# A change to a kernel

A Trainium2 kernel in raw Bass. Each change is traced through the code before it is run; then its result is given, and at the end why.

## The inputs

From the reference program:

~~~python
D_MODEL = 1024
BATCH = 1
SEQ = 128
DEPTH = 2
DEC_BATCH = 1
DEC_SEQ = 256
PAST_LEN = 128
GRID_W = 64
EPS = 1e-6
CONV_CH = 512
CONV_WIDTH = 31
N_Q_HEADS = 8
N_KV_HEADS = 2
Q_PER_KV = N_Q_HEADS // N_KV_HEADS
HEAD_DIM = 128
Q_BLOCK = 128
ROPE_THETA = 10000.0
ATTN_WIDTH = N_Q_HEADS * HEAD_DIM
KV_WIDTH = N_KV_HEADS * HEAD_DIM
IN0_WIDTH = 2 * CONV_CH + ATTN_WIDTH + 2 * KV_WIDTH
OUT0_WIDTH = CONV_CH + ATTN_WIDTH
SPLIT0 = [CONV_CH, 2 * CONV_CH, 2 * CONV_CH + ATTN_WIDTH, 2 * CONV_CH + ATTN_WIDTH + KV_WIDTH]
RET_HEADS = 8
RET_DK = 128
RET_DV = 256
RET_CHUNK = 128
RET_QK_WIDTH = RET_HEADS * RET_DK
RET_V_WIDTH = RET_HEADS * RET_DV
IN1_WIDTH = 2 * RET_QK_WIDTH + 3 * RET_V_WIDTH
SPLIT1 = [RET_QK_WIDTH, 2 * RET_QK_WIDTH, 2 * RET_QK_WIDTH + RET_V_WIDTH, 2 * RET_QK_WIDTH + 2 * RET_V_WIDTH]
N_GROUPS = 4
EXPERTS_PER_GROUP = 4
N_EXPERTS = N_GROUPS * EXPERTS_PER_GROUP
EXPERT_FF = 512
TOP_K = 2
~~~

The reference program's inputs, by name, type and shape:

~~~text
x_prompt: float32 [1, 128, 1024]
x_sample: float32 [1, 256, 1024]
cache_k0: float32 [1, 2, 128, 128]
cache_v0: float32 [1, 2, 128, 128]
state_ret_fwd1: float32 [1, 8, 128, 256]
state_ret_bwd1: float32 [1, 8, 128, 256]
c: float32 [1, 1024]
c_ctx: float32 [1024]
norm_mix_g0: float32 [1024]
mod_w0: float32 [1024, 6144]
mod_b0: float32 [6144]
in_w0: float32 [1024, 2560]
conv_w0: float32 [31, 512]
conv_b0: float32 [512]
conv_norm_g0: float32 [512]
conv_norm_b0: float32 [512]
q_norm_g0: float32 [128]
k_norm_g0: float32 [128]
out_w0: float32 [1536, 1024]
norm_ffn_g0: float32 [1024]
moe_grp_w0: float32 [1024, 4]
moe_grp_b0: float32 [4]
moe_rtr_w0: float32 [4, 1024, 4]
moe_rtr_b0: float32 [4, 4]
moe_w_gate0: float32 [16, 1024, 512]
moe_w_up0: float32 [16, 1024, 512]
moe_w_down0: float32 [16, 512, 1024]
norm_mix_g1: float32 [1024]
mod_w1: float32 [1024, 6144]
mod_b1: float32 [6144]
in_w1: float32 [1024, 8192]
ret_decay_fwd1: float32 [8]
ret_decay_bwd1: float32 [8]
out_w1: float32 [2048, 1024]
norm_ffn_g1: float32 [1024]
moe_grp_w1: float32 [1024, 4]
moe_grp_b1: float32 [4]
moe_rtr_w1: float32 [4, 1024, 4]
moe_rtr_b1: float32 [4, 4]
moe_w_gate1: float32 [16, 1024, 512]
moe_w_up1: float32 [16, 1024, 512]
moe_w_down1: float32 [16, 512, 1024]
final_norm_g: float32 [1024]
~~~

## The kernel

This version passes the check below. Parts that the changes do not touch are left out, as marked.

~~~python
from contextlib import ExitStack
import numpy as np
import concourse.bass as bass
from concourse import mybir
F32 = mybir.dt.float32
I32 = mybir.dt.int32
U32 = mybir.dt.uint32
ALU = mybir.AluOpType
ACT = mybir.ActivationFunctionType
AX = mybir.AxisListType.X
P = 128
D = 1024
KD = D // P
TT = 3
NT = TT * P
SLOT = 4096
NRING = 6
NSLOT = 8
# ... lines 19 to 23 left out
MODW, MODS = 2048, 4
# ... lines 25 to 33 left out
NG, EG, NE = 4, 4, 16
PAIRS = NE // 2
FF = 512
CAP = 64
OVC = CAP // 2
OVS = (NT - CAP) // OVC
MORE = 10
DIRECT = PAIRS - 2
# ... lines 42 to 74 left out
RET = plan_retention()
# ... lines 76 to 79 left out
def plan_taps():
    left, order, prior = {}, [], None
    for n in range(3 * TAPS):
# ... lines 83 to 86 left out
        order.append((b, left[b]))
        left[b] += 1
        prior = b
    return order
# ... lines 91 to 102 stand in the diff
            STREAM.append((kind, layer, c))
            PLACE.append(slots[i % len(slots)])
# ... lines 105 to 109 left out
    done = {key: max(n for n, k in enumerate(use) if k == key) for key in first}
    held = [None] * 5
    for key in first:
# ... lines 113 to 119 stand in the diff
        if key and key not in seen:
# ... lines 121 to 127 stand in the diff
BEFORE = [max([j for j in range(i) if PLACE[j] == PLACE[i]], default=None) for i in range(len(STREAM))]
JOBS = {}
# ... lines 130 to 145 left out
STEPS = ((5, 4, 1), (9, 4, 5))
# ... lines 147 to 155 left out
PAIR_NO = {st: n for n, st in enumerate(STEPS1)}
# ... lines 157 to 165 left out
UNTIL = {e: n for n, e in enumerate(SHARED)}
# ... lines 167 to 172 left out
def backbone_kernel(nc, x_in, cst, par, fgain, cache_k, cache_v, st_in, mod_w, in_w, out_w, w_gate,
                    w_up, w_down, y_out, new_k, new_v, st_out):
    with ExitStack() as ctx:
        def sb(name, shape, dt=F32):
            return ctx.enter_context(nc.sbuf_tensor(name, shape, dt))[:]
        def sem(name):
            return ctx.enter_context(nc.semaphore(name))
# ... lines 180 to 183 left out
        gate_row = sb("gate_row", [P, 2, D])
        C = sb("C", [P, C_ALL])
        V = sb("V", [P, V_ALL])
        cond = sb("cond", [P, KD, 32])
        modc = sb("modc", [P, 2, 48, 2])
        gain = sb("gain", [P, 4, KD, 2])
        stat = sb("stat", [P, 64])
        counts = sb("counts", [P, PAIRS], I32)
        idx = sb("idx", [P, PAIRS], U32)
        idx2 = sb("idx2", [P, 2, TT], U32)
        brow = sb("brow", [P, PAIRS], I32)
        AREA = LOW + 2 * SLOT
        area = sb("area", [P, AREA])
        ident, ones = C[:, C_ID:C_ID + P], C[:, C_ONE:C_ONE + P]
# ... lines 198 to 204 stand in the diff
            o = LOW + (i - NRING) * SLOT
            return area[:, o:o + SLOT]
# ... lines 207 to 223 left out
        h, G, hid, hidT = m(TT, D), m(2, D), m(FF), m(4, P)
# ... lines 225 to 229 left out
        xn = h
        parts = ysb[:, 0:NT].rearrange("p (a b) -> p a b", a=TT)
        diag_f = G.rearrange("p a b -> p (a b)").rearrange("p (c k j) -> p c k j", c=2, k=KD)
        hc = cutter((hT.rearrange("p a b -> p (a b)"), KD * NT))
        gT, gT_ov, y_ov = hc(KD, P), hc(KD, P), hc(D)
        over = y_ov[:, 0:TT * NE * OVS].rearrange("p (a b) -> p a b", b=OVS)
        more = y_ov[:, 512:512 + PAIRS * OVS].rearrange("p (a b) -> p a b", b=OVS)
        tri = y_ov[:, 640:640 + PAIRS * PAIRS].rearrange("p (a b) -> p a b", b=PAIRS)
        gT_few = gT_ov.rearrange("p a b -> p (a b)")[:, NT:NT + KD * UROWS].rearrange("p (a b) -> p a b", a=KD)
        selT = gT_ov.rearrange("p a b -> p (a b)")[:, 0:NT].rearrange("p (a b) -> p a b", a=TT)
# ... lines 240 to 246 stand in the diff
        vv = a0(4, KH, HD)
        kT = a0(KH, 4, P)
        kc = a0(KH, HD)
        qT, ctap = a0(QH, NT), a0(2, CVN)
        oT = slot(5)[:, 0:QH * NT].rearrange("p (a b) -> p a b", a=QH)
        diag_0 = slot(5)[:, 0:2 * D].rearrange("p (c k j) -> p c k j", c=2, k=KD)
        tm = tmp2.rearrange("p a b c -> p (a b c)")
        squares = slot(5)[:, 2 * D:2 * D + 4 * HD]
        qk_cos, qk_sin = (slot(5)[:, 3 * D + 512 * i:3 * D + 512 * i + 512].rearrange("p (a t n) -> p a t n", a=2, t=2)
                          for i in range(2))
        sig = tm[:, 0:CB * NT].rearrange("p (a b) -> p a b", a=CB)
# ... lines 258 to 269 left out
        v1.append(s7(TT, 512))
# ... lines 271 to 274 left out
        sg1.append(a1(2, TT, 512))
        mixT, mix, stout, rtmp = a1(4, NT), a1(TT, DV), a1(2, DV), a1(2, 512)
        qtok = yr.rearrange("p a b c -> p a (b c)")
        smask_v = smask.rearrange("p a b c -> p (a b c)").rearrange("p (a b) -> p a b", a=TT)
# ... lines 279 to 285 stand in the diff
            "sumsq", "rms", "xn_ready", "xnT_mm", "hT_dve", "hT_act", "x_ready"))
        diag_ready, gate_mm, gate_copied, proj_mm, out_slot, out_mm, out_add = map(sem, (
            "diag_ready", "gate_mm", "gate_copied", "proj_mm", "out_slot", "out_mm", "out_add"))
        sig_done, glu_done, qk_copied, qk_sq, qk_rms, qk_ready, qkT_mm, qkT_copied = map(sem, (
            "sig_done", "glu_done", "qk_copied", "qk_sq", "qk_rms", "qk_ready", "qkT_mm", "qkT_copied"))
        s_mm, s_max, exp_done, pr_ready, prT_mm, prT_copied, o_mm, o_copied, kv_out = map(sem, (
            "s_mm", "s_max", "exp_done", "pr_ready", "prT_mm", "prT_copied", "o_mm", "o_copied", "kv_out"))
        pad_zero, conv_pool, conv_dve, ln_mm, ln_var, ln_std, z_ready, zT_mm, aT_ready = map(sem, (
            "pad_zero", "conv_pool", "conv_dve", "ln_mm", "ln_var", "ln_std", "z_ready", "zT_mm", "aT_ready"))
        router_part, router_copied = sem("router_part"), sem("router_copied")
        router_mm, route_d, route_e, mem_ready, rank_mm, counts_ready, hback_mm, h_copied = map(sem, (
            "router_mm", "route_d", "route_e", "mem_ready", "rank_mm", "counts_ready", "hback_mm", "h_copied"))
        sel_ready, idx_mm, idx_ready, h_stored, gath_mm, gath_copied, egate_mm, eup_mm, silu_done, hid_ready = map(sem, (
            "sel_ready", "idx_mm", "idx_ready", "h_stored", "gath_mm", "gath_copied", "egate_mm", "eup_mm", "silu_done",
            "hid_ready"))
        hidT_mm, hidT_copied, down_mm, y_copied, pair_stored, rows_ready, y1_scaled = map(sem, (
            "hidT_mm", "hidT_copied", "down_mm", "y_copied", "pair_stored", "rows_ready", "y1_scaled"))
        early_ready = sem("early_ready")
        qk_inv = sem("qk_inv")
        hsum_ready, term_ready, prod_mm, sums_done = map(sem, ("hsum_ready", "term_ready", "prod_mm", "sums_done"))
        prod_copied = sem("prod_copied")
        yd_filled, combined, selw_ready, selT_mm, selT_copied, y_gated, scat_mm, x_added = map(sem, (
            "yd_filled", "combined", "selw_ready", "selT_mm", "selT_copied", "y_gated", "scat_mm", "x_added"))
        g_loaded = [sem("g_loaded0"), sem("g_loaded1")]
        y1_back, y2_back = ([sem(f"y{i}_back{t}") for t in range(TT)] for i in (1, 2))
        expert_free = [sem("gate_free"), sem("up_free"), sem("down_free")]
        ov_pe, ov_act, ov_dve, ov_key, ov_stored = map(sem, ("ov_pe", "ov_act", "ov_dve", "ov_key", "ov_stored"))
        ov_picks = sem("ov_picks")
        dec_ready, mask_exp, mask_ready, job_copied, rope_done, turn_mm, turn_copied = map(sem, (
            "dec_ready", "mask_exp", "mask_ready", "job_copied", "rope_done", "turn_mm", "turn_copied"))
        kd_ready, rA_mm, smask_ready, st1_ready, rB_mm, yr_ready, yr_sq, yr_rms, mix_ready = map(sem, (
            "kd_ready", "rA_mm", "smask_ready", "st1_ready", "rB_mm", "yr_ready", "yr_sq", "yr_rms", "mix_ready"))
        mixT_mm, mixT_copied, stout_ready, state_out = map(sem, ("mixT_mm", "mixT_copied", "stout_ready", "state_out"))
        st_loaded = [sem("st_loaded0"), sem("st_loaded1")]
        y_ready, y_stored, fg_loaded = sem("y_ready"), sem("y_stored"), sem("fg_loaded")
        dve_chain, pool_chain = sem("dve_chain"), sem("pool_chain")
        def target(step):
            part = int(step[1])
            dst = sg1[part % 2][:, "fb".index(step[0]), :, :] if step[0] in "fb" else {
                "q": qtok, "k": ktok, "v": v1[part % 2]}[step[0]]
            return dst.rearrange("p a b -> p (a b)")
        def need(eng, s, value):
            if not isinstance(value, int) or value > 0:
                eng.wait_ge(s, value)
        def cols(t):
            return slice(t * P, (t + 1) * P)
# ... lines 332 to 338 stand in the diff
            return slot(PLACE[i]).rearrange("p (k n) -> p k n", n=MODW if kind == "mod" else D if wide else 512)
        def released(eng, i):
            kind, l, c = STREAM[i]
            if kind == "mod":
                eng.wait_ge(mod_mm, 12 * l + c + 1)
            elif kind == "in":
                eng.wait_ge(proj_mm, JOBS[(l, c, CB - 1 if l == 0 and c < 2 else TT - 1)])
            elif kind == "out" and l == 0:
                s = [1, 2, 0].index(c)
                eng.wait_ge(out_slot if s < 2 else out_mm, s + 1 if s < 2 else 6)
            elif kind == "out":
                eng.wait_ge(out_mm, 6 + OUT_NO[("out", c, 5)])
            else:
                eng.wait_ge(expert_free[c % 6 // 2], PAIRS * l + c // 6 + 1)
        block = ctx.enter_context(nc.Block())
        @block.sync
        def _(sp):
            def fill(i, src):
                sp.dma_start(slot(PLACE[i]), src).then_inc(ring_loaded[PLACE[i]], 16)
# ... lines 358 to 360 left out
            def expert(l, c):
                return (w_gate, w_up, w_down)[c % 6 // 2][l][c // 6 * 2 + c % 2]
            def kept(l, k):
                if l == 0 and k == 5:
                    sp.wait_ge(out_slot, 2)
                elif l == 0 and k > 5:
                    sp.wait_ge(o_mm, 2 * TT)
                    sp.wait_ge(kv_out, 64)
                    sp.wait_ge(conv_pool, 1)
                elif l == 1 and k == SUMS:
                    sp.wait_ge(proj_mm, LAST_JOB)
                    sp.wait_ge(sums_done, 6 * len(STEPS1) - 4)
                elif l == 1 and k == 4:
                    sp.wait_ge(mix_ready, 6)
                    sp.wait_ge(rB_mm, TT * 6)
                elif l == 1 and k == 6:
                    sp.wait_ge(rA_mm, 3 * RH)
                    sp.wait_ge(smask_ready, RH)
                    sp.wait_ge(kd_ready, RH)
                elif l == 1 and k > 4:
                    sp.wait_ge(rB_mm, TT * RH)
                    sp.wait_ge(yr_sq, RH)
            sp.dma_start(V[:, :], par).then_inc(par_loaded, 16)
            sp.dma_start(C[:, :], cst).then_inc(par_loaded, 16)
            for i, (kind, l, c) in enumerate(STREAM):
                if i == 2:
                    for t in range(TT):
                        sp.dma_start(x[:, t, :], x_in[t * P:(t + 1) * P, :]).then_inc(x_loaded[t], 16)
                if kind != "moe":
# ... lines 390 to 392 left out
                    elif kind == "in":
                        src = in_w[l][c if l == 0 else STEP_CHUNK[c[0]] + int(c[1])]
                    else:
                        src = out_w[l][c]
                    if PLACE[i] == TERMS and l == 1 and kind == "out":
# ... lines 398 to 404 stand in the diff
            sp.wait_ge(expert_free[2], 2 * PAIRS - 1)
            sp.dma_start(fg, fgain).then_inc(fg_loaded, 16)
            for t in range(TT):
                sp.wait_ge(y_ready, t + 1)
                sp.dma_start(y_out[t * P:(t + 1) * P, :], h[:, t, :]).then_inc(y_stored, 16)
            sp.wait_ge(y_stored, 16 * TT)
        @block.tensor
        def _(pe):
# ... lines 413 to 419 left out
            def modulation(l, chunks):
                for c in chunks:
                    g, part = 3 * l + c // MODS, c % MODS
# ... lines 423 to 436 left out
            def norm_turn(s):
                if s == 1:
                    pe.wait_ge(x_ready, TT)
# ... lines 440 to 582 left out
            def experts(l):
# ... lines 584 to 612 left out
                pe.wait_ge(h_copied, 6 * l + 6)
                base = PAIRS * l
# ... lines 615 to 621 stand in the diff
                        mm = pe.matmul(PS[:, 7, p:p + 1], sel_ov[:, t, :], C[:, C_TOK + t:C_TOK + t + 1],
                                       start=t == 0, stop=t == TT - 1)
                    mm.then_inc(idx_mm, 1)
                def turn_tokens(p):
                    pe.wait_ge(g_loaded[p - DIRECT], 16 * (l + 1))
                    for half in range(2):
                        for i in range(4):
                            k = 4 * half + i
                            mm = pe.transpose(PS[:, 2 + half, i * P:(i + 1) * P], G[:, p - DIRECT, k * P:(k + 1) * P], ident)
                        mm.then_inc(gath_mm, 1)
                def up(j, g, W):
# ... lines 633 to 639 stand in the diff
                        mm = pe.transpose(PS[:, 4, i * P:(i + 1) * P], hid[:, i * P:(i + 1) * P], ident)
                    return mm
                def down(half, W):
# ... lines 643 to 649 stand in the diff
                        k = 4 * half + i
                        for t in range(TT):
# ... lines 652 to 662 left out
                def up_few(j, W):
                    for k in range(KD):
                        for half in range(2):
# ... lines 666 to 672 stand in the diff
                        for half in range(2):
# ... lines 674 to 680 stand in the diff
                    for k in range(KD):
                        for t in range(TT):
                            mm = pe.matmul(PS[:, 2, k * UROWS:(k + 1) * UROWS], h[:, t, k * P:(k + 1) * P],
                                           sel_ov[:, t, 0:UROWS], start=t == 0, stop=t == TT - 1)
                    mm.then_inc(ov_pe, 1)
                    pe.wait_ge(ov_act, b + 1)
                    if p >= DIRECT:
                        pe.wait_ge(x_added, 6 * (2 * l + p - DIRECT) + 6)
                    up_few(0, W[0:2]).then_inc(ov_pe, 1)
                    up_few(1, W[2:4]).then_inc(ov_pe, 1)
                    if p >= DIRECT:
                        pe.wait_ge(ov_dve, c + 1)
                        turn_picks(sel_ov).then_inc(ov_pe, 1)
                    pe.wait_ge(ov_dve, c + (1 if p < DIRECT else 2))
                    for i in range(2):
                        mm = pe.transpose(PS[:, 4, i * P:(i + 1) * P], hid[:, i * P:(i + 1) * P], ident)
                    mm.then_inc(ov_pe, 1)
                    pe.wait_ge(ov_act, b + 3)
                    down_few(W[4:6]).then_inc(ov_pe, 1)
                    if p >= DIRECT:
                        for t, bank in FEW_BACK:
                            pe.wait_ge(ov_dve, c + (3 if t else 4))
# ... lines 703 to 706 left out
                            if t:
                                mm.then_inc(ov_pe, 1)
                        mm.then_inc(ov_pe, 1)
                def pair(p):
                    g, direct = base + p, p >= DIRECT
                    a, b, c, _, e = unit_counts(l, p)
# ... lines 713 to 719 stand in the diff
                    W += [here(6 * p + 2), here(6 * p + 3)]
                    up(1, gT, W[2:4]).then_inc(eup_mm, 1)
                    if p + 1 < DIRECT:
                        pe.wait_ge(sel_ready, DIRECT * l + p + 2)
                        gather(0, sel).then_inc(gath_mm, 1)
                        gather(1, sel).then_inc(gath_mm, 1)
                    elif p + 1 < PAIRS:
                        turn_tokens(p + 1)
                    if direct:
                        need(pe, x_added, 6 * d)
                        need(pe, ov_dve, c)
# ... lines 731 to 734 left out
                    n = pe.value_load(counts[0:1, p:p + 1], min_val=0, max_val=NT)
                    pe.wait_ge(hid_ready, g + 1)
# ... lines 737 to 743 stand in the diff
                    W += [here(6 * p + 4), here(6 * p + 5)]
                    pe.wait_ge(hidT_copied, g + 1)
                    need(pe, y_copied, 2 * (DIRECT * l + min(p, DIRECT)))
                    need(pe, ov_act, b)
                    for half in range(2):
# ... lines 749 to 756 stand in the diff
                            scatter(p, n6).then_inc(scat_mm, 1)
                    with pe.If(n > CAP):
                        if p + 1 < PAIRS:
                            pe.wait_ge(gath_copied, 2 * g + 4)
                        if direct:
                            pe.wait_ge(x_added, 6 * d + 2)
# ... lines 763 to 769 stand in the diff
                                with pe.Else():
# ... lines 771 to 779 stand in the diff
                        pe.sem_inc(ov_pe, da * OVS)
                    pe.nop()
                pe.wait_ge(sel_ready, DIRECT * l + 1)
                gather(0, sel).then_inc(gath_mm, 1)
                pe.wait_ge(counts_ready, l + 1)
                gather(1, sel).then_inc(gath_mm, 1)
                for p in range(PAIRS):
# ... lines 787 to 917 left out
        def _(act):
# ... lines 919 to 925 left out
            def preload(func):
                act.activation(stat[:, 62:63], eps, func)
            def norm_stats(s, t):
                if s and t == 0:
                    preload(ACT.Sqrt)
                if s == 0:
# ... lines 932 to 938 stand in the diff
                l, shift = s // 2, 24 * (s % 2)
# ... lines 940 to 964 left out
            def gate_copies(s, banks, rows=range(4)):
                for i in rows:
                    act.wait_ge(gate_mm, 4 * s + i + 1)
                    act.activation(gate_row[:, i // 2, (i % 2) * 512:(i % 2) * 512 + 512],
                                   PS[:, banks[i % len(banks)], :], ACT.Copy).then_inc(gate_copied, 1)
            act.sem_inc(ov_stored, 16)
# ... lines 971 to 986 left out
            for n in range(3 * TT):
# ... lines 988 to 993 left out
                for i in range(len(heads)):
                    a = act.activation(squares[:, i * HD:(i + 1) * HD], PS[:, n % 3, i * HD:(i + 1) * HD], ACT.Square,
                                       accum_out=stat[:, r + 8 + i:r + 9 + i])
# ... lines 997 to 1058 left out
            def experts(l):
# ... lines 1060 to 1071 left out
                base = PAIRS * l
# ... lines 1073 to 1083 left out
                def unit(p, a, b, at, stored, n, bound):
# ... lines 1085 to 1088 left out
                    with act.If(n < bound):
                        act.sem_inc(expert_free[0], 1)
                        act.wait_ge(ov_pe, a + 3)
                        act.sem_inc(expert_free[1], 1)
                    act.wait_ge(ov_pe, a + 4)
                    if p >= DIRECT:
                        act.activation(selT.rearrange("p a b -> p (a b)"), PS[:, 7, 0:NT], ACT.Copy)
                        act.wait_ge(ov_pe, a + 5)
                    act.activation(hidT[:, 0:2, :].rearrange("p a b -> p (a b)"), PS[:, 4, 0:HALF], ACT.Copy).then_inc(ov_act, 1)
                    if p < DIRECT:
                        act.wait_ge(ov_pe, a + 5)
                        act.wait_ge(ov_stored, stored)
                        act.activation(y_ov[:, 0:512], PS[:, 5, :], ACT.Copy).then_inc(ov_act, 1)
                        act.wait_ge(ov_act, b + 4)
                        for half in range(2):
                            act.dma_start(yd[bass.ds(at, UROWS), half * 512:half * 512 + 512],
                                          y_ov[64 * half:64 * half + UROWS, 0:512]).then_inc(ov_stored, 16)
                    else:
                        act.wait_ge(ov_pe, a + 6)
                        act.sem_inc(ov_act, 1)
# ... lines 1109 to 1111 left out
                def pair(p):
                    g, direct = base + p, p >= DIRECT
                    a, b, c, o, _ = unit_counts(l, p)
                    da, db, dc = STEPS[direct]
# ... lines 1116 to 1122 left out
                    with act.If(n < CAP + 1):
                        act.sem_inc(expert_free[0], 1)
                        act.wait_ge(eup_mm, g + 1)
                        act.sem_inc(expert_free[1], 1)
                    if p + 1 < PAIRS:
                        gathered(p + 1)
                    if direct:
                        act.wait_ge(selT_mm, d + 1)
# ... lines 1131 to 1137 stand in the diff
                        act.wait_ge(down_mm, 2 * g + 2)
                    else:
# ... lines 1140 to 1147 left out
                        at = act.value_load(brow[0:1, p:p + 1], min_val=0, max_val=YROWS - P)
                        act.wait_ge(ov_stored, 32 * o + 16)
# ... lines 1150 to 1156 stand in the diff
                                         u * OVC + CAP + OVC + 1)
                                with act.Else():
                                    act.wait_ge(ov_act, u * db + b)
                                    act.sem_inc(ov_act, db)
                                    if not direct:
# ... lines 1162 to 1173 stand in the diff
                        need(act, ov_act, b)
                        act.sem_inc(ov_act, db * OVS)
                        if not direct:
                            act.wait_ge(ov_stored, 32 * o + 16)
                            act.sem_inc(ov_stored, 32 * OVS)
# ... lines 1179 to 1181 left out
                for p in range(PAIRS):
# ... lines 1183 to 1188 left out
            def copy_products(a):
                n, part = PAIR_NO[a], int(a[1])
# ... lines 1191 to 1220 left out
            for ev in RET:
# ... lines 1222 to 1228 left out
                elif kind == "job" and ev in COPY_NO:
                    act.wait_ge(proj_mm, JOBS[(1, a, b)])
                    bank, part = UNTIL[ev] % 3, int(a[1])
# ... lines 1232 to 1237 left out
                    dst = {"q": qtok, "k": ktok, "v": v1[part % 2]}.get(a[0])
                    if a[0] in "fb":
                        dst = sg1[part % 2][:, "fb".index(a[0]), :, :]
# ... lines 1241 to 1262 left out
                elif kind == "B":
# ... lines 1264 to 1266 left out
                    for t in range(TT):
                        for d in range(2):
                            out = (spare if a == RH - 1 else mix, smask_v)[d][:, t, :]
                            i = act.activation(out, yr[:, t, d, :], ACT.Square,
                                               accum_out=stat[:, 16 + 2 * t + d:17 + 2 * t + d])
                    i.then_inc(yr_sq, 1)
                    act.wait_ge(yr_sq, a + 1)
                    act.activation(stat[:, 24:30], stat[:, 16:22], ACT.Sqrt, bias=eps, scale=1.0 / DV).then_inc(yr_rms, 1)
# ... lines 1275 to 1295 left out
        def _(pool):
# ... lines 1297 to 1310 left out
            def experts(l):
                base = PAIRS * l
                for t in range(TT):
# ... lines 1314 to 1319 stand in the diff
                                            ).then_inc(g_loaded[p - DIRECT], 16)
                pool.wait_ge(rows_ready, l + 1)
                pool.wait_ge(yd_filled, 16 * MORE)
                pool.wait_ge(pair_stored, 16 * DIRECT * (l + 1))
# ... lines 1324 to 1331 stand in the diff
            for i in range(MORE):
                pool.dma_start(yd[(DIRECT + i) * P:(DIRECT + i + 1) * P, :], C[:, 0:D]).then_inc(yd_filled, 16)
# ... lines 1334 to 1352 left out
        def _(dve):
# ... lines 1354 to 1413 left out
            def gate_diag(s, chunks=range(2)):
                l, piece = s // 2, 16 + 24 * (s % 2)
                for c in chunks:
                    dve.tensor_tensor(diags[s][:, c, :, :], ident.unsqueeze(1).to_broadcast([P, KD, P]),
                                      modc[:, l, piece:piece + KD, c].unsqueeze(2).to_broadcast([P, KD, P]),
                                      ALU.mult).then_inc(diag_ready, 1)
# ... lines 1420 to 1433 left out
            last = [None] * 3
# ... lines 1435 to 1512 left out
            for t in range(TT):
                dve.wait_ge(ln_mm, t + 1)
                link(dve.bn_stats(stat[:, 16:22], PS[:, 6 + t % 2, :]))
                dve.bn_aggr(stat[:, 56:58], stat[:, 16:22]).then_inc(ln_var, 1)
                dve.wait_ge(ln_std, t + 1)
                link(dve.reciprocal(stat[:, 60:61], stat[:, 58 + t % 2:59 + t % 2]))
                dve.tensor_scalar(z[:, t, :], PS[:, 6 + t % 2, :], stat[:, 56:57], stat[:, 60:61],
                                  ALU.subtract, ALU.mult).then_inc(z_ready, 1)
            dve.wait_ge(gate_copied, 4)
            for i in range(6):
# ... lines 1523 to 1529 stand in the diff
                    i.then_inc(x_ready, 1)
                else:
                    mark(i)
            def experts(l):
# ... lines 1534 to 1575 left out
                base = PAIRS * l
                def picks(p, dst):
                    keys = key[:, :, 2 * p:2 * p + 2].unsqueeze(3).to_broadcast([P, TT, 2, CAP])
                    places = iota_cap.unsqueeze(1).unsqueeze(1).to_broadcast([P, TT, 2, CAP])
# ... lines 1580 to 1654 left out
                def pair(p):
                    g, direct, last = base + p, p >= DIRECT, p == PAIRS - 1
                    a, b, c, _, e = unit_counts(l, p)
                    d = 2 * l + p - DIRECT
                    da, db, dc = STEPS[direct]
                    n = dve.value_load(counts[0:1, p:p + 1], min_val=0, max_val=NT)
                    if DIRECT <= p + 3 < PAIRS:
                        picks(p + 3, sel_ov).then_inc(early_ready, 1)
                    if p + 1 <= DIRECT:
                        dve.wait_ge(gath_mm, 2 * g + 2)
                        if p + 1 < DIRECT:
                            picks(p + 1, sel).then_inc(sel_ready, 1)
# ... lines 1667 to 1689 stand in the diff
                    if direct:
                        dve.wait_ge(down_mm, 2 * g + 1)
# ... lines 1692 to 1695 left out
                    def unit(a, b, c):
                        if direct:
                            dve.wait_ge(ov_pe, a + 1)
                            weighted_few(p).then_inc(ov_dve, 1)
                        dve.wait_ge(ov_act, b + 2)
                        dve.wait_ge(ov_pe, a + 3)
                        dve.tensor_tensor(hid[:, 0:HALF], sgate[:, 0:HALF], PS[:, 1, 0:HALF], ALU.mult).then_inc(ov_dve, 1)
                        if direct:
                            dve.wait_ge(ov_pe, a + 6)
                            for k in (1, 0):
# ... lines 1706 to 1709 left out
                                i.then_inc(ov_dve, 1)
                            for n3, (t, bank) in enumerate(FEW_BACK):
                                dve.wait_ge(ov_pe, a + 7 + n3)
                                i = dve.tensor_tensor(x[:, t, :], x[:, t, :],
                                                      PS[:, bank:bank + 2, :].rearrange("p a b -> p (a b)"), ALU.add)
                            i.then_inc(ov_dve, 1)
                            dve.wait_ge(ov_dve, c + 5)
                    with dve.If(n > CAP):
                        need(dve, ov_pe, a)
                        more_picks(p, e + 1, CAP)
                        if direct:
                            for n6 in range(2 * TT):
                                dve.wait_ge(scat_mm, 6 * d + n6 + 1)
                                add(p, n6).then_inc(x_added, 1)
# ... lines 1724 to 1730 stand in the diff
                                    more_picks(p, u + e + 2, OVC)
                                with dve.Else():
                                    dve.wait_ge(ov_dve, u * dc + c)
                                    dve.sem_inc(ov_dve, dc)
                                    dve.wait_ge(ov_picks, u + e + 1)
# ... lines 1736 to 1747 stand in the diff
                    with dve.Else():
                        if direct:
                            for n6 in range(2 * TT):
                                dve.wait_ge(scat_mm, 6 * d + n6 + 1)
                                add(p, n6).then_inc(x_added, 1)
                                if last and BACK[n6][1]:
                                    dve.wait_ge(x_added, 6 * d + n6 + 1)
                                    dve.sem_inc(x_ready, 1)
                        need(dve, ov_dve, c)
                        dve.sem_inc(ov_dve, dc * OVS)
                        need(dve, ov_picks, e)
                        dve.sem_inc(ov_picks, OVS + 1)
                        need(dve, ov_key, e)
                        dve.sem_inc(ov_key, OVS + 1)
# ... lines 1762 to 1789 left out
            def pair_sums(a, b):
# ... lines 1791 to 1804 left out
                dst = target(a)
                middle, last = dst[:, 512 + HALF:1024 + HALF], dst[:, 1024 + HALF:1536]
# ... lines 1807 to 1826 left out
            order = list(RET)
# ... lines 1828 to 1969 left out
        return nc.dram_tensor(name, shape, _mybir.dt.from_np(_np.dtype("float32")), kind="ExternalOutput").ap()
# ... lines 1971 to 1989 left out
~~~

## The check

Each version is built for the chip and then run in the instruction-level simulator with its race detector on. The run must end, and the outputs must be finite and agree with the reference within bounds. A version can fail by a data race, a semaphore race, a deadlock, NaN or inf, wrong values, a read of memory that it has not written, or a refusal by the build. The simulator fills memory that was never written with NaN and refuses most reads of bytes that still belong to an earlier tile. The race detector takes semaphore waits and drains, with what follows from them, as order. Queue order serves between TensorE's matmuls and transposes, except in the row-tile case below; on another engine it does not order a compute instruction's write after an earlier compute instruction's read, whatever the distance. It also counts as data races, when nothing orders them, two engines on one PSUM bank and 32-partition quadrant, reads included; two matmuls from different row tiles of one tiling mode into one bank and quadrant; and two Pool instructions in which different Q7 cores both read or both write the same 16 partitions, the cores being counted from each operand's start partition. A wait on an engine's compute instruction covers its earlier compute instructions. Most reads of SBUF or PSUM bytes last written under another tensor's name are refused, padding included.

## Change 1, to the kernel above

~~~diff
--- before.py
+++ after.py
@@ -91,12 +91,19 @@
 TAP_ORDER = plan_taps()
 STREAM, PLACE = [], []
 MOE_SLOTS = ((2, 3, 6, 7, 4, 0, 5, 1), (4, 6, 2, 0, 5, 7, 3, 1))
-LANDING = 6 * DIRECT - 2
+APART = NSLOT
+LANDING = 6 * DIRECT - 3
 TERMS, SUMS = 1, 2
 HALF = 256
 def moe_slots(order):
     n = len(order)
-    return [order[(c if c < LANDING + n else c + 1) % n] for c in range(6 * PAIRS)]
+    return [order[(c if c < LANDING + n else c + 1) % n] for c in range(6 * PAIRS - 1)]
+def put_moe(layer):
+    places = dict(zip(range(1, 6 * PAIRS), moe_slots(MOE_SLOTS[layer])))
+    places[0] = APART
+    for c in [*range(1, NSLOT + 1), 0, *range(NSLOT + 1, 6 * PAIRS)]:
+        STREAM.append(("moe", layer, c))
+        PLACE.append(places[c])
 def plan_stream():
     def put(kind, layer, chunks, slots):
         for i, c in enumerate(chunks):
@@ -113,7 +120,7 @@
         i = min(range(5), key=lambda i: -1 if held[i] is None else done[held[i]])
         held[i] = key
         put(key[0], key[1], [key[2]], [i])
-    put("moe", 0, range(6 * PAIRS), moe_slots(MOE_SLOTS[0]))
+    put_moe(0)
     seen = []
     for kind, step, _ in RET:
         key = ("in", 1, step) if kind == "job" else ("out", 1, step) if kind == "out" else None
@@ -121,7 +128,7 @@
             seen.append(key)
     for n, (kind, layer, c) in enumerate(seen):
         put(kind, layer, [c], [TERMS if n == len(seen) - 1 else (3, 0)[n % 2]])
-    put("moe", 1, range(6 * PAIRS), moe_slots(MOE_SLOTS[1]))
+    put_moe(1)
 plan_stream()
 INDEX = {key: i for i, key in enumerate(STREAM)}
 USES = [sum(PLACE[j] == PLACE[i] for j in range(i)) for i in range(len(STREAM))]
@@ -198,7 +205,6 @@
         eps = C[:, C_EPS:C_EPS + 1]
         iota_cap = C[:, C_IOTA:C_IOTA + CAP]
         iota4 = C[:, C_IOTA4:C_IOTA4 + 4]
-        junk = gate_row[:, 0, :]
         def slot(i):
             if i < NRING:
                 return ring[:, i * SLOT:(i + 1) * SLOT]
@@ -240,7 +246,7 @@
         ygate = [ysb, y_ov]
         back = [slot(MOE_SLOTS[l][LANDING % NSLOT]).rearrange("p (a b) -> p a b", a=4) for l in range(2)]
         y1, y2 = ([[back[l][:, c, :], back[l][:, 2 + c, :], G[:, c, :]] for l in range(2)] for c in range(2))
-        fg = slot(MOE_SLOTS[1][1])[:, 0:D]
+        fg = slot(MOE_SLOTS[1][0])[:, 0:D]
         a0 = cutter((area, AREA))
         apad, cv, tmp2 = a0(CB, APAD), a0(CB, CVN), a0(2, HQK, HD)
         modrow, qk = a0(2, 512), a0(TT, HQK, HD)
@@ -279,7 +285,7 @@
         diag_1 = sg1[1].rearrange("p a b c -> p (a b c)")[:, 0:2 * D].rearrange("p (c k j) -> p c k j", c=2, k=KD)
         diags = [diag_0, diag_f, diag_1, diag_f]
         par_loaded, x_loaded, cache_loaded = sem("par_loaded"), [sem(f"x_loaded{t}") for t in range(TT)], sem("cache_loaded")
-        ring_loaded = [sem(f"ring_loaded{i}") for i in range(NSLOT)]
+        ring_loaded = [sem(f"ring_loaded{i}") for i in range(NSLOT + 1)]
         cond_ready, mod_mm, mod_copied, mod_col_mm, mod_ready, gain_ready = map(sem, (
             "cond_ready", "mod_mm", "mod_copied", "mod_col_mm", "mod_ready", "gain_ready"))
         sumsq, rms, xn_ready, xnT_mm, hT_dve, hT_act, x_ready = map(sem, (
@@ -332,7 +338,7 @@
         def cnd(t):
             return 0 if t == 0 else 1
         def arrived(eng, i):
-            eng.wait_ge(ring_loaded[PLACE[i]], 16 * (USES[i] + 1))
+            eng.wait_ge(ring_loaded[PLACE[i]], (32 if PLACE[i] == APART else 16) * (USES[i] + 1))
         def wslot(i):
             kind, _, c = STREAM[i]
             wide = kind == "out" or (kind == "moe" and c % 6 >= 4)
@@ -398,7 +404,13 @@
                         sp.wait_ge(proj_mm, LAST_JOB)
                     fill(i, src)
                 else:
-                    if c < NSLOT:
+                    if c == 0:
+                        sp.wait_ge(x_ready, TT * (2 * l + 1))
+                        for half, dst in enumerate((gate_row, G)):
+                            sp.dma_start(dst.rearrange("p a b -> p (a b)"), expert(l, c)[:, half * 2 * D:(half + 1) * 2 * D]
+                                         ).then_inc(ring_loaded[APART], 16)
+                        continue
+                    if c <= NSLOT:
                         kept(l, PLACE[i])
                     free(i)
                     fill(i, expert(l, c))
@@ -615,7 +627,10 @@
                 def here(c):
                     i = INDEX[("moe", l, c)]
                     arrived(pe, i)
-                    return wslot(i)
+                    if PLACE[i] == APART:
+                        return [v.rearrange("p a b -> p (a b)")[:, 512 * k:512 * k + 512] for v in (gate_row, G) for k in range(4)]
+                    w = wslot(i)
+                    return [w[:, k, :] for k in range(4 if c % 6 >= 4 else KD)]
                 def token_rows(p):
                     pe.wait_ge(early_ready, 2 * l + p - DIRECT + 1)
                     for t in range(TT):
@@ -633,7 +648,7 @@
                     for k in range(KD):
                         for e in range(2):
                             mm = pe.matmul(PS[64 * e:64 * e + 64, j, :], g[:, k, 64 * e:64 * e + 64],
-                                           W[e][:, k, :], start=k == 0, stop=k == KD - 1)
+                                           W[e][k], start=k == 0, stop=k == KD - 1)
                     return mm
                 def hid_turn():
                     for i in range(4):
@@ -643,7 +658,7 @@
                     for k in range(4):
                         for e in range(2):
                             mm = pe.matmul(PS[64 * e:64 * e + 64, 5 + half, :], hidT[:, k, 64 * e:64 * e + 64],
-                                           W[e][:, k, half * 512:half * 512 + 512], start=k == 0, stop=k == 3)
+                                           W[e][k][:, half * 512:half * 512 + 512], start=k == 0, stop=k == 3)
                     return mm
                 def gather(half, pick):
                     for i in range(4):
@@ -666,7 +681,7 @@
                             for e in range(2):
                                 o = 64 * half + OVC * e
                                 mm = pe.matmul(PS[o:o + OVC, j, 0:HALF], gT_few[:, k, OVC * e:OVC * e + OVC],
-                                               W[e][:, k, half * HALF:half * HALF + HALF], start=k == 0, stop=k == KD - 1)
+                                               W[e][k][:, half * HALF:half * HALF + HALF], start=k == 0, stop=k == KD - 1)
                     return mm
                 def down_few(W):
                     for k in range(4):
@@ -674,7 +689,7 @@
                             for e in range(2):
                                 o = 64 * half + OVC * e
                                 mm = pe.matmul(PS[o:o + OVC, 5, :], hidT[:, k % 2, 64 * (k // 2) + OVC * e:64 * (k // 2) + OVC * e + OVC],
-                                               W[e][:, k, half * 512:half * 512 + 512], start=k == 0, stop=k == 3)
+                                               W[e][k][:, half * 512:half * 512 + 512], start=k == 0, stop=k == 3)
                     return mm
                 def unit(p, a, b, c, e, W):
                     pe.wait_ge(ov_picks, e + 1)
@@ -713,7 +728,7 @@
                     da, db, dc = STEPS[direct]
                     d = 2 * l + p - DIRECT
                     pe.wait_ge(gath_copied, 2 * g + 2)
-                    if p == DIRECT + 1:
+                    if p == 2:
                         pe.wait_ge(gate_copied, 4 * s + 4)
                     W = [here(6 * p), here(6 * p + 1)]
                     up(0, gT, W).then_inc(egate_mm, 1)
@@ -737,7 +752,7 @@
                     hid_turn().then_inc(hidT_mm, 1)
                     if DIRECT <= p + 3 < PAIRS:
                         token_rows(p + 3)
-                    if p == DIRECT:
+                    if p == 1:
                         gate_rows(s, (0, 1, 2, 3), [0])
                         pe.wait_ge(gath_copied, 2 * g + 4)
                         gate_rows(s, (0, 1, 2, 3), [1])
@@ -749,8 +764,6 @@
                         down(half, W[4:6]).then_inc(down_mm, 1)
                     if direct:
                         pe.wait_ge(selT_copied, d + 1)
-                        if p == DIRECT:
-                            pe.wait_ge(gate_copied, 4 * s + 4)
                         for n6 in range(2 * TT):
                             if n6 < 3 or n6 == 4:
                                 pe.wait_ge(y_gated, 4 * d + (1, 2, 3, 0, 4)[n6])
@@ -763,7 +776,10 @@
                         else:
                             pe.wait_ge(y_copied, 2 * (DIRECT * l + p) + 2)
                         unit(p, a, b, c, e, W)
-                        with pe.If(n > CAP + OVC):
+                        with pe.If(n < CAP + OVC + 1):
+                            pe.wait_ge(ov_pe, a + da)
+                            pe.sem_inc(ov_pe, da * (OVS - 1))
+                        with pe.Else():
                             with pe.Fori(1, OVS) as u:
                                 with pe.If(n > u * OVC + CAP):
                                     unit(p, u * da + a, u * db + b, u * dc + c, u + e, W)
@@ -771,9 +787,6 @@
                                     pe.wait_ge(ov_pe, u * da + a)
                                     pe.sem_inc(ov_pe, da)
                                 pe.nop()
-                        with pe.Else():
-                            pe.wait_ge(ov_pe, a + da)
-                            pe.sem_inc(ov_pe, da * (OVS - 1))
                         pe.nop()
                     with pe.Else():
                         need(pe, ov_pe, a)
@@ -932,7 +945,7 @@
                     act.wait_ge(x_loaded[t], 16)
                 else:
                     act.wait_ge(x_ready, TT * (s - 1) + t + 1)
-                act.activation(junk, x[:, t, :], ACT.Square, accum_out=stat[:, t:t + 1]).then_inc(sumsq, 1)
+                act.activation(xn[:, t, :], x[:, t, :], ACT.Square, accum_out=stat[:, t:t + 1]).then_inc(sumsq, 1)
                 act.wait_ge(sumsq, TT * s + t + 1)
                 act.activation(stat[:, 4 + t:5 + t], stat[:, t:t + 1], ACT.Sqrt, bias=eps, scale=1.0 / D).then_inc(rms, 1)
             def norm_evac(s, t):
@@ -1131,7 +1144,7 @@
                         act.activation(selT.rearrange("p a b -> p (a b)"), PS[:, 7, 0:NT], ACT.Copy).then_inc(selT_copied, 1)
                     act.wait_ge(hidT_mm, g + 1)
                     act.activation(hidT.rearrange("p a b -> p (a b)"), PS[:, 4, :], ACT.Copy).then_inc(hidT_copied, 1)
-                    if p == DIRECT:
+                    if p == 1:
                         gate_copies(s, (0, 1, 2, 3))
                     at = 0
                     if direct:
@@ -1150,7 +1163,13 @@
                         store(ysb, at, pair_stored)
                     with act.If(n > CAP):
                         unit(p, a, b, at + P, 32 * o + 16, n, CAP + OVC + 1)
-                        with act.If(n > CAP + OVC):
+                        with act.If(n < CAP + OVC + 1):
+                            act.wait_ge(ov_act, b + db)
+                            act.sem_inc(ov_act, db * (OVS - 1))
+                            if not direct:
+                                act.wait_ge(ov_stored, 32 * o + 48)
+                                act.sem_inc(ov_stored, 32 * (OVS - 1))
+                        with act.Else():
                             with act.Fori(1, OVS) as u:
                                 with act.If(n > u * OVC + CAP):
                                     unit(p, u * da + a, u * db + b, at + u * UROWS + P, u * 32 + 32 * o + 16, n,
@@ -1162,12 +1181,6 @@
                                         act.wait_ge(ov_stored, u * 32 + 32 * o + 16)
                                         act.sem_inc(ov_stored, 32)
                                 act.nop()
-                        with act.Else():
-                            act.wait_ge(ov_act, b + db)
-                            act.sem_inc(ov_act, db * (OVS - 1))
-                            if not direct:
-                                act.wait_ge(ov_stored, 32 * o + 48)
-                                act.sem_inc(ov_stored, 32 * (OVS - 1))
                         act.sem_inc(expert_free[2], 1)
                     with act.Else():
                         act.sem_inc(expert_free[2], 1)
@@ -1314,6 +1327,7 @@
                     pool.wait_ge(h_copied, 6 * l + 2 * t + 2)
                     pool.dma_start(hd[l][t * P:(t + 1) * P, :], h[:, t, :]).then_inc(h_stored, 16)
                 pool.wait_ge(h_stored, 16 * TT * (l + 1))
+                pool.wait_ge(gate_copied, 8 * l + 8)
                 for p in range(DIRECT, PAIRS):
                     pool.wait_ge(idx_ready, 2 * l + p - DIRECT + 1)
                     pool.indirect_dma_start(G[:, p - DIRECT, :], None, hd[l], bass.IndirectOffsetOnAxis(idx[:, p:p + 1], 0)
@@ -1324,8 +1338,6 @@
                 pool.wait_ge(ov_stored, 32 * OVS * DIRECT * (l + 1) + 16)
                 pool.wait_ge(expert_free[2], base + DIRECT)
                 for t in range(TT):
-                    if t == 2:
-                        pool.wait_ge(gate_copied, 8 * l + 8)
                     for dst, c, landed in ((y1, 0, y1_back), (y2, 1, y2_back)):
                         pool.indirect_dma_start(dst[l][t], None, yd[0:YROWS, :], bass.IndirectOffsetOnAxis(idx2[:, c, t:t + 1], 0)
                                                 ).then_inc(landed[t], 16)
@@ -1523,7 +1535,8 @@
                 t, half = i // 2, i % 2
                 s = slice(half * 512, half * 512 + 512)
                 dve.wait_ge(out_mm, i + 1)
-                part = tm[:, (i % 5) * 512:(i % 5) * 512 + 512]
+                o = (0, 1, 2, 3, 4, 2)[i] * 512
+                part = tm[:, o:o + 512]
                 link(dve.tensor_tensor(part, PS[:, i, :], gate_row[:, cnd(t), s], ALU.mult))
                 i = dve.tensor_tensor(x[:, t, s], x[:, t, s], part, ALU.add)
                 if half:
@@ -1667,23 +1680,21 @@
                         else:
                             link(picks(p + 1, sel))
                             weighted(p + 1, sel).then_inc(selw_ready, 1)
-                    elif p == DIRECT:
-                        dve.wait_ge(gath_mm, 2 * g + 2)
-                        gate_diag(s, [0])
-                    else:
+                    elif last:
                         dve.wait_ge(selT_mm, d)
                         link(picks(p, sel))
                         weighted(p, sel).then_inc(selw_ready, 1)
                         for t in range(TT):
                             back_to_x(t)
+                    if p == 1:
+                        dve.wait_ge(expert_free[0], base + 1)
+                        gate_diag(s)
                     dve.wait_ge(silu_done, g + 1)
                     dve.wait_ge(eup_mm, g + 1)
                     dve.tensor_tensor(hid, sgate, PS[:, 1, :], ALU.mult).then_inc(hid_ready, 1)
                     if DIRECT <= p + 3 < PAIRS:
                         token_rows(p + 3)
                     if p == DIRECT:
-                        dve.wait_ge(gath_mm, 2 * g + 4)
-                        gate_diag(s, [1])
                         dve.wait_ge(gate_copied, 4 * s + 4)
                         dve.wait_ge(pair_stored, 16 * DIRECT * (l + 1))
                         dve.wait_ge(ov_stored, 32 * OVS * DIRECT * (l + 1) + 16)
@@ -1724,7 +1735,13 @@
                             dve.wait_ge(x_added, 6 * d + 6)
                         unit(a, b, c)
                         more_picks(p, e + 2, OVC)
-                        with dve.If(n > CAP + OVC):
+                        with dve.If(n < CAP + OVC + 1):
+                            dve.wait_ge(ov_dve, c + dc)
+                            dve.sem_inc(ov_dve, dc * (OVS - 1))
+                            dve.wait_ge(ov_picks, e + 2)
+                            dve.sem_inc(ov_picks, OVS - 1)
+                            dve.sem_inc(ov_key, OVS - 1)
+                        with dve.Else():
                             with dve.Fori(1, OVS) as u:
                                 with dve.If(n > u * OVC + CAP):
                                     unit(u * da + a, u * db + b, u * dc + c)
@@ -1736,12 +1753,6 @@
                                     dve.sem_inc(ov_picks, 1)
                                     dve.sem_inc(ov_key, 1)
                                 dve.nop()
-                        with dve.Else():
-                            dve.wait_ge(ov_dve, c + dc)
-                            dve.sem_inc(ov_dve, dc * (OVS - 1))
-                            dve.wait_ge(ov_picks, e + 2)
-                            dve.sem_inc(ov_picks, OVS - 1)
-                            dve.sem_inc(ov_key, OVS - 1)
                         dve.nop()
                         if last:
                             dve.sem_inc(x_ready, TT)
~~~

### Trace

1. Inventory, in the diff's order.
 - Plan: `LANDING` goes from 34 to 33. `moe_slots` covers 47 chunks. `put_moe` sends chunk 0 to place 8 (`APART`) and chunks 1 to 47 to ring places, with chunk 0 streamed after chunk 8.
 - `junk` is removed and the ACT squares go to `xn` (h).
 - `fg` moves to `MOE_SLOTS[1][0]`. `back` keeps its formula with the new `LANDING`.
 - `ring_loaded` gets a ninth semaphore, and `arrived` counts 32 for place 8.
 - Sync: chunk 0 goes by two DMAs into `gate_row` and `G` after `x_ready`.
 - PE: `W[e][k]` lists replace the 3-D views. The gate rows move from pair 6 to pair 1, and the wait on `gate_copied` moves to pair 2.
 - PE, ACT, DVE: the inner If/Else arms are swapped.
 - Pool: the `gate_copied` wait moves ahead of the token loads into `G`.
 - DVE: the `tm` piece of i=5 moves from 0 to 2. `gate_diag` moves to pair 1 behind `expert_free[0]`.

2. Chunk 0's bytes. `gate_row` is [P, 2, 1024], 2048 columns, and `G` is the same, so the halves `expert(l, c)[:, 0:2048]` and `[:, 2048:4096]` fill them. `here` cuts each into four blocks of 512, eight in all, matching KD=8 at k=0..7. Two DMAs of 16 give 32 per layer. `USES` is 0, then 1, so the waits are 32 and 64, each the full count. That closes.

3. Do earlier readers of `gate_row` and `G` finish before that fill? `x_ready` must reach 3 (l=0) or 9 (l=1). For l=0 the last increment comes from the last out-add, after `tensor_tensor(part, PS[:, i, :], gate_row[...])` for all six pieces. The `gate_row` reads of l=0 are therefore covered. `G` aliases earlier work areas whose full layouts are left out; the out-projection has completed by then, and the printed lines show no later reader.

4. Can the moved diagonal overwrite chunk 0 while it is in use? At p=1 the DVE waits on `expert_free[0]` at base+1. ACT gives that increment in pair 0 on the n<=CAP arm, or in `unit` under `n < bound`, after the last unit's gate phase. PE writes the gate rows at p=1 later, and ACT copies them into `gate_row` after `gate_mm`. Pool then waits on `gate_copied` at 8l+8 before it loads tokens into `G`: for l=0 that is 8, for s=1 at 4s+4=8; for l=1 it is 16 with s=3. The counts match.

5. The swapped arms. With OVS = (384-64)/32 = 10, for n<=96 each engine adds nine steps, for example `da * (OVS - 1)`; otherwise `Fori(1, OVS)` runs u=1..9. `n < CAP + OVC + 1` is n<97, the complement of the old n>96. Only the arms' order has changed.

6. The `tm` piece. ACT now writes `xn[:, 0, :]` once `x_ready` is 1, while DVE still has i=2..5 to do. The new offsets for those are 2, 3, 4, 2, so pieces 0 and 1 are no longer touched after the first increment. DVE's reuse of piece 2 needs i=2's add to have ended; `link` orders the DVE chain as far as printed. The offset of `tm` against `h` is left out, so this cannot be fully closed.

7. The slot plan, by hand. Chunk c has list index c-1. Index 33 (chunk 34, a down weight of pair 5) takes `order[33 % 8]` = `order[1]`. Index 40 takes `order[0]`, index 41 takes `order[42 % 8]` = `order[2]`, and index 46 takes `order[47 % 8]` = `order[7]`. So `order[1]` is not reused after chunk 34, and Pool's landing waits for `expert_free[2]` at base+6, which is pair 5. Within the MoE stream that closes. `fg` in `order[0]` last holds chunk 41 (pair 6), and the wait is 2*PAIRS-1 = 15, pair 6 of layer 1. That closes too.

8. Which physical slot is the landing? Layer 0's order is (2, 3, 6, 7, 4, 0, 5, 1). The old 34 % 8 = 2 gave slot 6, in `area`. The new 33 % 8 = 1 gives slot 3, in the ring. Layer 1's order gives slot 6 now. So y1 and y2 for t=0 and 1 of layer 0 land in slot 3: four rows of 1024, the whole slot.

9. Who next writes slot 3? After `put_moe(0)` comes `put(kind, layer, [c], [TERMS if n == len(seen) - 1 else (3, 0)[n % 2]])`. At n=0 that is slot 3. Layer 1's first in-projection chunk is thus filled into the landing slot. At n=2 it is slot 3 again.

10. Does anything make Sync wait until DVE has read the landed rows? `BEFORE` for that fill is the last earlier use of place 3, chunk 34, for which `released` asks `expert_free[2]` >= 6. The body of `free` is left out, but `BEFORE` and `released` know only STREAM uses, and the landing is not one. `kept` is called only on the MoE branch. The extra wait printed for `TERMS` concerns place 1 out chunks.

11. Does an earlier Sync wait cover it? Sync issues chunk 47 first: slot 1, previous index 39, chunk 40, pair 6, down, so `expert_free[2]` >= 7. ACT gives the seventh at the end of pair 6, after `down_mm` of that pair. DVE runs `back_to_x(t)` only under `elif last`, in pair 7. Nothing before ACT's increment depends on that read.

12. Pool's indirect loads start after `expert_free[2]` >= 6 plus store waits and finish on `y1_back`/`y2_back`. No printed Sync wait names these, `combined`, or x. The Trainium skill's DMA page says nothing orders DMAs across engines except a completion semaphore that is waited on. So Sync's fill of slot 3 is unordered both with Pool's landing writes and with DVE's reads. The old landing in slot 6 lay outside the (3, 0) rotation and TERMS=1, so this overlap is new.

13. Remaining places. `W[e][k][:, ...]` keeps the operands legal for TensorE. Down lists have four entries of 1024, up lists eight of 512. Deadlock at chunk 0: the `x_ready` count waited for does not depend on the same layer's MoE weights, and chunks 1 to 8 sit in eight distinct slots filled before it; no cycle is seen.

14. Weighing. The slot-3 overlap has no ordering edge on any schedule, and the race detector works from waits. Wrong values could follow, but the race would be met first. The hidden `tm`/`h` layout is a lesser doubt of the same kind. The forecast is a data race in SBUF slot 3 between layer 1's first weight fill and layer 0's returned expert rows.

Verdict before the run: it fails with a data race (chance of passing: 9 in 100).

### Result

The version failed with a data race.

~~~text
RaceCondition: Single-core race (core 0)
WRITE(area) without proper synchronization with prior op READ(area) which is PE instruction #1219, but this WRITE is only synchronized with PE instructions through #1186. The current op is SDMA packets on SWDGE queue 0 (qPoolDynamic) engines 0,1,2,3,4,5,6,7,8,9,10,11,12,13,14,15 (#20 on engine 0).
Prior Instruction I-3552 :  PE Matmult wait:S[g_loaded1]>=16 out=[dt.float32@PS_set+1024:[[4096, 128], [1, 128]]] in=[dt.float32@C_set:[[1623, 128], [1, 128]], dt.float32@area_set+5872:[[17292, 128], [1, 128]]] start_tensor_calc=True stop_tensor_calc=True is_transpose=True tile_size=(128, 128) tile_position=(0, 0) 
Current Instruction I-12221 :  PL DMACopy out=[dt.float32@area_set+5872:[[17292, 128], [1, 1024]]] in=[dt.float32@yd_set:[[1024, 2048], [1, 1024]], dt.uint32@idx2_set+5:[[6, 128], [1, 1]], R[Pool_last_index_12219]] queue=qPoolDynamic mode=Copy oob_is_err=True cce_op=AluOpType.bypass single_packet=False ant_dge_precooked=False  update:S[y2_back2]+=16
~~~

## Trying a fix

Pool's copy with `y2_back2` writes `dst[l][2]`, which is `G[:, 1, :]` (area+5872), in layer 0. PE #1219, waiting on `g_loaded1`, is a transpose of `turn_tokens(7)`, issued inside pair 6 and reading the same bytes. Pool has only `expert_free[2]` at base+6, the end of pair 5, so it knows PE to #1186. The old `gate_copied` wait at t=2 followed gate rows issued after those transposes. The change moved the gate rows to pair 1 and the wait ahead of the token loads. Pool needs the second `gath_mm` of pair 7: two per pair make `2 * PAIRS * (l + 1)`. The same lost landing protection stands in steps 9 to 12: layer 1's first fill of slot 3 likely awaits no reader of the landed rows, so it needs `x_ready` at 6.

~~~diff
--- before.py
+++ after.py
@@ -401,4 +401,6 @@
                     else:
                         src = out_w[l][c]
+                    if l == 1 and kind == "in":
+                        sp.wait_ge(x_ready, 2 * TT)
                     if PLACE[i] == TERMS and l == 1 and kind == "out":
                         sp.wait_ge(proj_mm, LAST_JOB)
@@ -1339,4 +1341,6 @@
                 pool.wait_ge(expert_free[2], base + DIRECT)
                 for t in range(TT):
+                    if t == 2:
+                        pool.wait_ge(gath_mm, 2 * PAIRS * (l + 1))
                     for dst, c, landed in ((y1, 0, y1_back), (y2, 1, y2_back)):
                         pool.indirect_dma_start(dst[l][t], None, yd[0:YROWS, :], bass.IndirectOffsetOnAxis(idx2[:, c, t:t + 1], 0)
~~~

PE reaches the sixteenth `gath_mm` without needing the returned rows, so Pool's wait cannot close a cycle, and it covers the transposes from both halves of `G`. DVE raises `x_ready` to 6 after `back_to_x`, before any layer 1 in-projection weight is needed. The counts of both semaphores stay unchanged. The remaining risk is a hidden fault in layer 1, where chunk 0 enters `G` over left-out work areas, or the unprinted offset of `tm` against `h`. Chance of passing: 77 in 100.

The patched version passed the check.

The run confirms the repair of the named race (the patched version was not run on a chip): Pool's `gath_mm` wait cures it. "Pool has only `expert_free[2]`" is false: `rows_ready`, `yd_filled`, `pair_stored` and `ov_stored` are waited on too, and `gate_copied` earlier, but by the message all of them together reach PE only through #1186. "The same lost landing protection" is not right either: for `G` the gate rows behind a wait moved to pair 1, while for slot 3 the landing itself moved into a slot that layer 1 fills first. The slot 3 wait guesses at left-out `free`, and no run tested it alone. It gives up filling layer 1's in-projection weights before `x_ready` is 6. For slot 3 alone, a landing slot outside the (3, 0) rotation is another place to mend; it would not cure the race in `G`.

## Why change 1 failed

The deciding rule comes from the check: a write must be ordered after the last reader on another engine, by semaphore waits or drains and what follows from them. Before the change, Pool's `gate_copied` wait at t=2 gave that order only by implication, through ACT's copies of gate rows that PE wrote later in pair 6. A chip would be exposed too: the Trainium skill's architecture page says engines synchronize only through semaphores, so a DMA could overwrite tokens not yet transposed (not run).

The trace in hindsight. The forecast of a data race was right. The cause named was another: the trace reached a race on slot 3 between Sync's fill and the landing rows.

Step 4 traced the moved wait only as far as the token loads and never asked what its old place had protected. Step 8 followed "y1 and y2 for t=0 and 1" and dropped t=2, which lands in `G`.

Step 14's "The forecast is a data race in SBUF slot 3" therefore names another place than the reported one, and its "no ordering edge on any schedule" says more than the printed lines show. Step 12's "No printed Sync wait names these, `combined`, or x" overlooks `sp.wait_ge(x_ready, TT * (2 * l + 1))` at chunk 0; in layer 0 that asks for 3, which is reached before the landing, so it does not order the fill of slot 3.

Steps 9 to 12 rest on the unprinted body of `free` and other left-out Sync lines, and the runs leave them open: the first stopped at another race, and the patched version carries both waits at once. On step 6's doubt about `tm`, the patched version keeps those lines and the detector reported no race there.

To carry over. When a wait is moved or its producer is issued earlier, list every buffer access the old wait ordered by implication, and check that each later write, such as an indirect landing, is still ordered after the last reader, directly or by implication.
